# A change to a kernel

A Trainium2 kernel in raw Bass. Each change is traced through the code before it is run; then its result is given, and at the end why.

## The inputs

From the reference program:

~~~python
D_MODEL = 2048
BATCH = 1
SEQ = 256
DEPTH = 1
GLA_HEADS = 4
GLA_DK = 256
GLA_DV = 512
GLA_GATE_RANK = 16
GLA_GATE_TEMP = 16.0
GLA_CHUNK = 64
DSA_HEADS = 16
DSA_HEAD_DIM = 128
IDX_HEADS = 16
IDX_DIM = 64
DSA_TOPK = 256
DSA_QBLOCK = 128
MEM_LEN = 256
XATTN_HEADS = 4
XATTN_HEAD_DIM = D_MODEL // XATTN_HEADS
PEER_HEADS = 8
PEER_NKEYS = 128
PEER_NEXPERTS = PEER_NKEYS * PEER_NKEYS
PEER_KEY_DIM = 256
PEER_HALF = PEER_KEY_DIM // 2
PEER_TOPK = 16
PEER_BLOCK = 64
ROPE_THETA = 10000.0
RMS_EPS = 1e-6
IN_WIDTHS = (
    GLA_HEADS * GLA_DK,
    GLA_HEADS * GLA_DK,
    GLA_HEADS * GLA_DV,
    GLA_HEADS * GLA_DV,
    GLA_GATE_RANK,
    DSA_HEADS * DSA_HEAD_DIM,
    DSA_HEAD_DIM,
    DSA_HEAD_DIM,
    IDX_HEADS * IDX_DIM,
    IDX_DIM,
    IDX_HEADS,
    D_MODEL,
    D_MODEL,
)
IN_DIM = sum(IN_WIDTHS)
kernel_name = "hybrid_gla_dsa_peer_block"
_drawn_inputs = setup_inputs
def setup_inputs(seed: int = 0) -> dict:
    key = jax.random.key(seed)
    ks = jax.random.split(key, 24)
    f32 = jnp.float32
    D = D_MODEL
    L = DEPTH
    def nrm(k, shape, scale):
        return jax.random.normal(k, shape, f32) * scale
    def gain(k, shape):
        return 1.0 + 0.02 * jax.random.normal(k, shape, f32)
    return {
        "x": nrm(ks[0], (BATCH, SEQ, D), 1.0),
        "mem": nrm(ks[1], (BATCH, MEM_LEN, D), 1.0),
        "positions": jnp.broadcast_to(jnp.arange(SEQ, dtype=jnp.int32), (BATCH, SEQ)),
        "norm_mix_g": gain(ks[2], (L, D)),
        "w_in": nrm(ks[3], (L, D, IN_DIM), D ** -0.5),
        "gla_gate_w2": nrm(ks[4], (L, GLA_GATE_RANK, GLA_HEADS * GLA_DK), GLA_GATE_RANK ** -0.5),
        "gla_gate_b": nrm(ks[5], (L, GLA_HEADS * GLA_DK), 0.1),
        "gla_head_norm_g": gain(ks[6], (L, GLA_HEADS, GLA_DV)),
        "w_proj_gla": nrm(ks[7], (L, GLA_HEADS * GLA_DV, D), (GLA_HEADS * GLA_DV) ** -0.5),
        "w_proj_dsa": nrm(ks[8], (L, DSA_HEADS * DSA_HEAD_DIM, D), (DSA_HEADS * DSA_HEAD_DIM) ** -0.5),
        "w_out": nrm(ks[9], (L, D, D), D ** -0.5),
        "norm_x_g": gain(ks[10], (L, D)),
        "norm_mem_g": gain(ks[11], (L, D)),
        "w_xq": nrm(ks[12], (L, D, XATTN_HEADS * XATTN_HEAD_DIM), D ** -0.5),
        "w_xk": nrm(ks[13], (L, D, XATTN_HEADS * XATTN_HEAD_DIM), D ** -0.5),
        "w_xv": nrm(ks[14], (L, D, XATTN_HEADS * XATTN_HEAD_DIM), D ** -0.5),
        "w_xo": nrm(ks[15], (L, XATTN_HEADS * XATTN_HEAD_DIM, D), (XATTN_HEADS * XATTN_HEAD_DIM) ** -0.5),
        "norm_ffn_g": gain(ks[16], (L, D)),
        "peer_wq": nrm(ks[17], (L, D, PEER_HEADS * PEER_KEY_DIM), D ** -0.5),
        "peer_sub_keys": nrm(ks[18], (L, PEER_HEADS, 2, PEER_NKEYS, PEER_HALF), PEER_HALF ** -0.5),
        "peer_u": nrm(ks[19], (L, PEER_NEXPERTS, D), D ** -0.5),
        "peer_v": nrm(ks[20], (L, PEER_NEXPERTS, D), 0.5),
        "norm_final_g": gain(ks[21], (D,)),
    }
def setup_inputs(seed=0):
    import zlib
    import numpy as np
    out = dict(_drawn_inputs(seed))
    spreads = {}
    factors = {'gla_head_norm_g': 2.787,
     'norm_x_g': 4.819,
     'norm_mem_g': 3.886,
     'norm_final_g': 7.622,
     'norm_ffn_g': 5.867}
    for name, (base, spread) in spreads.items():
        noise = np.random.default_rng([zlib.crc32(name.encode()), seed]).standard_normal(out[name].shape)
        drawn = base * np.exp(spread * noise) if base else spread * noise
        out[name] = jnp.asarray(drawn.astype(out[name].dtype))
    for name, factor in factors.items():
        out[name] = (out[name] * factor).astype(out[name].dtype)
    return out
~~~

## The kernel

This version passes the check below. Parts that the changes do not touch are left out, as marked.

~~~python
from contextlib import ExitStack, contextmanager
import numpy as np
import concourse.bass as bass
from concourse import mybir
F32 = mybir.dt.float32
F32R = mybir.dt.float32r
I32 = mybir.dt.int32
U32 = mybir.dt.uint32
ALU = mybir.AluOpType
ACT = mybir.ActivationFunctionType
AX = mybir.AxisListType
P = 128
T = 256
TT = T // P
D = 2048
KT = D // P
# ... lines 17 to 25 left out
PEER_H, NKEYS, PTOP = 8, 128, 16
GROUPS = TT * PEER_H
RING = 8
BATCH = 4
VCOLS = D // 2
PLACES = 8
SPREAD = 16
# ... lines 33 to 49 left out
XO = XQ + 4
PQ = XO + 4
# ... lines 52 to 82 left out
class Chain:
    def __init__(self, eng, sem, apart):
        self.eng, self.sem, self.apart, self.base, self.n = eng, sem, apart, 0, 0
    def __call__(self, *steps):
        for ins in steps:
            ins.then_inc(self.sem, 1)
            self.n += 1
        self.apart(self.sem, self.base + self.n)
# ... lines 91 to 100 left out
        self.eng, self.met, self.value = eng, met, eng.alloc_register("wait_value")
# ... lines 102 to 111 left out
def hybrid_block(nc, a):
    ctx = ExitStack()
    sems = {}
    def sem(name):
        if name not in sems:
            sems[name] = ctx.enter_context(nc.semaphore(name))
        return sems[name]
    base = (nc.sbuf_base + 63) // 64 * 64
    K = 1024
    def sb(name, shape, at, dt=F32):
        return nc.alloc_sbuf_tensor_at("b_" + name, [P] + list(shape), dt, offset=base + int(at))[:]
    RAW, HI, LO, ACTV, ATTN, HT, SCR, MRG, WRK, SML = (0, 32 * K, 48 * K, 64 * K, 96 * K, 128 * K, 144 * K, 160 * K,
# ... lines 124 to 132 left out
    scr = sb("scr", [KT, T], SCR)
    merged = sb("merged", [KT, T], MRG)
    xN = sb("xN", [TT, D], MRG)
# ... lines 136 to 174 left out
    hN = sb("hN", [TT, D], WRK)
    xnN = sb("xnN", [TT, D], HT)
# ... lines 177 to 187 left out
    spread = sb("spread", [T, NKEYS], RAW)
    row_hot = sb("row_hot", [RING, NKEYS], MRG)
    col_hot = sb("col_hot", [SPREAD, NKEYS], MRG + 8 * K)
    e_hi = sb("e_hi", [2, BATCH, T], MRG, F32R)
    e_lo = sb("e_lo", [2, BATCH, T], MRG + 8 * K, F32R)
# ... lines 193 to 224 left out
    gsum = sb("gsum", [8], s2 + 96)
    stat = sb("stat", [8], s2 + 128)
# ... lines 227 to 248 left out
    def load_pair(sp, apart, p, sources):
        for c, (w, col) in enumerate(sources):
            rows = w.rearrange("(q k p) n -> q p k n", q=UQ, p=P)
            for q in range(UQ):
                apart(w_split, unit(p, c, q) - 2 * UQ + 1)
                sp.dma_start(raw[:, UQ * c + q], rows[q][:, :, bass.ds(col, CH)]).then_inc(w_landed[UQ * c + q], 16)
    def split_high(act, p, c):
        for q in range(UQ):
            act.wait_ge(w_landed[UQ * c + q], p * 16 + 16)
            wait(act, units_used, unit(p, c, q) - UQ + 1)
            act.activation(w_hi[:, q], raw[:, UQ * c + q], ACT.Copy).then_inc(w_high, 1)
    def split_low(dve, p, c):
        for q in range(UQ):
            dve.wait_ge(w_high, unit(p, c, q) + 1)
            dve.tensor_tensor(w_lo[:, q], raw[:, UQ * c + q], w_hi[:, q].bitcast(F32), ALU.subtract).then_inc(w_split, 1)
# ... lines 264 to 282 left out
    def evacuating(eng, split, p, evac, last=False):
        split(eng, p, 1)
        evac(p, 0)
        if not last:
            split(eng, p + 1, 0)
        evac(p, 1)
    def nothing(p, c):
# ... lines 290 to 296 left out
    def squares(eng, tag, src, quarters, on_activation=True):
        for q in quarters:
            k = slice(4 * q, 4 * q + 4)
            if on_activation:
                eng.activation(scr[:, k], src[:, k], ACT.Square).then_inc(sem("squares_activation"), 1)
            else:
                eng.tensor_tensor(scr[:, k], src[:, k], src[:, k], ALU.mult).then_inc(sem("squares_vector"), 1)
    def sum_tiles(dve, tag):
# ... lines 305 to 308 left out
        dve.tensor_reduce(rstd, scr.rearrange("p k t -> p t k"), AX.X, ALU.add).then_inc(sem("tile_sums"), 1)
# ... lines 310 to 312 left out
    def norm_root(act, tag):
        act.wait_ge(sem("norm_sums"), nth(NORMS, tag) + 1)
        act.activation(rstd, bank[6][:, 0:T], ACT.Sqrt, scale=1.0 / D, bias=const(EPSC)).then_inc(sem("norm_root"), 1)
    def norm_scale(dve, link, tag, src, row, quarters=range(4)):
# ... lines 317 to 326 left out
    def operand_high(act, tag, src, hi):
        for q in range(4):
            if tag in NORMS:
                normed(act, tag, q + 1)
            act.activation(hi[:, 4 * q:4 * q + 4], src[:, 4 * q:4 * q + 4], ACT.Copy).then_inc(sem("operand_high"), 1)
# ... lines 332 to 334 left out
    def operand_low(eng, tag, src, hi, lo, pool=False, quarters=range(4)):
        for q in quarters:
            if (q in LOW_BY_POOL[tag]) == pool:
                eng.wait_ge(sem("operand_high"), nth(OPERANDS, tag, 4) + q + 1)
                s = slice(4 * q, 4 * q + 4)
                eng.tensor_tensor(lo[:, s], src[:, s], hi[:, s].bitcast(F32), ALU.subtract
                                  ).then_inc(sem("operand_low_pool" if pool else "operand_low"), 1)
    def operand_ready(eng, tag, quarters=4):
        for pool in (False, True):
            n = sum((q in LOW_BY_POOL[tag]) == pool for q in range(quarters))
            if n:
                eng.wait_ge(sem("operand_low_pool" if pool else "operand_low"), lows_before(tag, pool) + n)
    TURNED = ("x", "mem")
    def turn_in(pe, tag, src, steps=range(8)):
        before = nth(TURNED, tag, 8)
        for j in steps:
            wait(pe, sem("copied_in"), before + j - 3 if j > 3 else 0)
            for k in range(2):
                for t in range(TT):
                    mm = pe.transpose(bank[2 + j % 4][:, k * T + t * P:k * T + (t + 1) * P],
                                      src[:, t, (2 * j + k) * P:(2 * j + k + 1) * P], ident)
            mm.then_inc(sem("turned_in"), 1)
    def copy_in(act, tag, dst, steps=range(8)):
        before = nth(TURNED, tag, 8)
        for j in steps:
            act.wait_ge(sem("turned_in"), before + j + 1)
            act.activation(dst[:, 2 * j:2 * j + 2], bank[2 + j % 4].rearrange("p (k t) -> p k t", k=2),
                           ACT.Copy).then_inc(sem("copied_in"), 1)
    def row_tile(k, first=False):
        return u_first[:, k - RING // 2] if first and RING // 2 <= k < RING else u_ring[:, k % RING]
    def over(eng, lo, hi, body):
        if hi - lo == 1:
            body(lo)
        else:
            with eng.Fori(lo, hi) as i:
                body(i)
    FIRST_DQ, LAST_DQ = 2 * DQ, 2 * GB - 1
    def chunk_in(s, lo, hi):
        return not isinstance(s, int) or lo <= s <= hi
    u_landed = [sem(f"u_landed{s}") for s in range(RING)]
    v_landed = [sem(f"v_landed{s}") for s in range(4)]
    w_in = a["w_in"][0]
    def square(name):
        return a[name][0]
    block = ctx.enter_context(nc.Block())
# ... lines 380 to 387 stand in the diff
            with sp.Fori(lo, hi) as i:
                load_pair(sp, apart, first + i, [(w, i * 2 * CH + col + c * CH) for c in range(2)])
        def gated(first, gate, w):
            with sp.Fori(0, 4) as i:
                load_pair(sp, apart, i * 2 + first, [(w_in, i * 2 * CH + COL[gate] + c * CH) for c in range(2)])
                load_pair(sp, apart, i * 2 + first + 1, [(w, i * 2 * CH + c * CH) for c in range(2)])
        stream(DQ, 0, 4, w_in, COL["d_q"])
        gated(GB, "gate_b", square("w_proj_dsa"))
        with sp.Fori(0, GLA_H) as h:
            load_pair(sp, apart, h * 3 + GL, [(w_in, h * DK + COL[n]) for n in ("g_q", "g_k")])
            load_pair(sp, apart, h * 3 + GL + 1, [(w_in, h * DV + COL["g_v"] + c * CH) for c in range(2)])
            load_pair(sp, apart, h * 3 + GL + 2, [(w_in, h * DV + COL["g_r"] + c * CH) for c in range(2)])
        gated(GA, "gate_a", square("w_proj_gla"))
        for first, name in ((XK, "w_xk"), (WO, "w_out"), (XV, "w_xv"), (XQ, "w_xq"), (XO, "w_xo"), (PQ, "peer_wq")):
            stream(first, 0, 4, square(name))
        sp.wait_ge(sem("dotted"), GROUPS * PTOP)
        v_rows = a["peer_v"][0]
        def load_values(b, first=False):
            for n in range(4 * BATCH):
                if not (first and n < 4):
                    apart(sem("v_split"), b * 4 * BATCH + (n - 3))
                rows = v_rows[bass.ds(b * 2 * BATCH * P + n // 2 * P, P)]
                sp.dma_start(v_raw[:, n % 4], rows[:, n % 2 * VCOLS:(n % 2 + 1) * VCOLS]).then_inc(v_landed[n % 4], 16)
        load_values(0, first=True)
        with sp.Fori(1, NKEYS // (2 * BATCH)) as b:
            load_values(b)
        sp.wait_ge(sem("v_split"), 2 * NKEYS - 2)
        sp.dma_start(gfin, a["norm_final_g"].partition_broadcast(P)).then_inc(sem("final_gain_landed"), 16)
        for t in range(TT):
            for n in range(4):
                sp.wait_ge(sem("out_ready"), 4 * t + n + 1)
                sp.dma_start(a["out"][0, t * P:(t + 1) * P, n * 512:(n + 1) * 512], hN[:, t, n * 512:(n + 1) * 512]
                             ).then_inc(sem("out_stored"), 16)
        sp.wait_ge(sem("out_stored"), 16 * TT * 4)
    @block.gpsimd
    def _(pool):
        apart = Apart(pool, sem("keep_ready"))
# ... lines 425 to 429 left out
        operand_low(pool, "x", scr, act_hi, act_lo, pool=True)
# ... lines 431 to 436 left out
        operand_low(pool, "mem", scr, act_hi, act_lo, pool=True)
        operand_low(pool, "merged", merged, att_hi, att_lo, pool=True)
        operand_low(pool, "h2", scr, att_hi, att_lo, pool=True)
        pool.wait_ge(sem("cross_scored"), XH)
        pool.dma_start(skN, a["peer_sub_keys"][0].rearrange("h s n d -> n (h s) d")).then_inc(sem("keys_landed"), 16)
        operand_low(pool, "h3", scr, att_hi, att_lo, pool=True)
        normed(pool, "h3")
        pool.wait_ge(sem("h_rows"), 8)
        for t in range(TT):
            pool.dma_start(xnN[:, t], a["norm_ffn_g"][0].partition_broadcast(P)).then_inc(sem("ffn_gain_landed"), 16)
        u_rows = a["peer_u"][0]
        def gather_rows(g, slot, early=False, chunk=None):
            pool.wait_ge(sem("routed"), g + 1)
            if not early:
                apart(sem("dotted"), g * PTOP + (1 - RING))
            pool.tensor_copy(stage_idx[:, slot], idx_all[:, bass.ds(g * PTOP, PTOP)]).then_inc(sem("idx_staged"), 1)
            apart(sem("idx_staged"), g + 1)
            for k in range(PTOP):
                if early and k == 0:
                    pool.wait_ge(units_used, unit(PQ, 0))
                if early and k == RING // 2:
                    pool.wait_ge(w_split, unit(END, 0))
                if early and k == RING + RING // 2:
                    pool.wait_ge(units_used, unit(END, 0))
                if not early or k >= RING:
                    apart(sem("dotted"), g * PTOP + (k - RING + 1))
# ... lines 463 to 473 stand in the diff
                    pool.wait_ge(sem("tables_turned"), c // PEER_H + 1)
                apart(sem("places_marked"), before)
                apart(sem("rows_marked"), before if count == SPREAD else 8 * SPREAD)
                pool.tensor_copy(stage_place, turned[:, :, bass.ds(c * SPREAD, SPREAD)]).then_inc(sem("place_staged"), 1)
                apart(sem("place_staged"), c + 1)
            for k in range(count) if part is None else range(4 * part, 4 * part + 4):
                if not isinstance(c, int) or c > 0:
                    apart(sem("token_spread"), c * SPREAD + (k + 1 - SPREAD))
                pool.tensor_scalar(col_hot[:, k], consts[:, C_IOTA:], stage_place[:, 1, k:k + 1], None, ALU.is_equal
                                   ).then_inc(sem("places_marked"), 1)
                if count == SPREAD:
                    if not isinstance(c, int) or c > 0 or k >= RING:
                        apart(sem("token_spread"), c * SPREAD + (k + 1 - RING))
                    pool.tensor_scalar(row_hot[:, k % RING], consts[:, C_IOTA:], stage_place[:, 0, k:k + 1],
                                       stage_place[:, 2, k:k + 1], ALU.is_equal, ALU.mult).then_inc(sem("rows_marked"), 1)
        gather_rows(0, 0, early=True)
        pool.wait_ge(sem("sims_ready"), PEER_H)
        gather_rows(1, 1)
# ... lines 492 to 505 stand in the diff
        for dst, src in ((gain_rows[G_MIX:G_X], a["norm_mix_g"][0].rearrange("(k p) -> k p", p=P)),
                         (gain_rows[G_X:G_MEM], a["norm_x_g"][0].rearrange("(k p) -> k p", p=P)),
                         (gain_rows[G_MEM:G_FFN], a["norm_mem_g"][0].rearrange("(k p) -> k p", p=P)),
                         (gain_rows[G_FFN:G_HEAD], a["norm_ffn_g"][0].rearrange("(k p) -> k p", p=P)),
                         (gain_rows[G_HEAD:G_BIAS], a["gla_head_norm_g"][0].rearrange("h (k p) -> (h k) p", p=P)),
# ... lines 511 to 517 stand in the diff
                          w_in[:, COL[name]:COL[name] + w].rearrange("(k p) n -> p k n", p=P)).then_inc(sem("small_landed"), 16)
        copy_in(act, "x", hT)
        act.wait_ge(sem("copied_in"), 8)
        squares(act, "x", hT, (0, 2))
        act.wait_ge(sem("gains_turned"), 1)
        act.activation(gains, bank[7][:, 0:G_ROWS], ACT.Copy).then_inc(sem("gains_ready"), 1)
        norm_root(act, "x")
        split_high(act, 0, 0)
        operand_high(act, "x", scr, act_hi)
# ... lines 527 to 529 left out
        def swap_halves(src, w, done):
            for s in range(0, P, w):
                o = s ^ w
                ins = act.activation(swap[s:s + w, 0:src.shape[1]], src[o:o + w], ACT.Copy)
            ins.then_inc(done, 1)
        act.wait_ge(sem("small_done"), 5)
        operand_ready(act, "x")
# ... lines 537 to 539 left out
        act.activation(vdN, bank[4][:, 0:TT * DH].rearrange("p (t d) -> p t d", t=TT), ACT.Copy)
        act.activation(idx_w, bank[5][:, 0:TT * IDX_H].rearrange("p (t h) -> p t h", t=TT), ACT.Copy, scale=IDX_H ** -0.5)
        act.activation(g_low[0:RANK], bank[7][0:RANK, 0:T], ACT.Copy).then_inc(sem("small_copied"), 1)
# ... lines 543 to 548 left out
        def dsa_exp(j, par):
            for hh in range(2):
                n = 2 * par + hh
                act.wait_ge(sem("dsa_max"), j * 2 + hh + 1)
                for t, (lo, hi) in enumerate(((0, 1), (1, 3))):
                    ins = act.activation(probs[:, n, lo:hi], probs[:, n, lo:hi], ACT.Exp,
                                         bias=negmax[:, 2 * n + t:2 * n + t + 1], accum_out=psums[:, 2 * n + t:2 * n + t + 1])
                ins.then_inc(sem("dsa_exp"), 1)
        def dsa_copy_turned(j, par):
            for hh in range(2):
                n = 2 * par + hh
                act.wait_ge(sem("dsa_turned"), j * 2 + hh + 1)
                act.activation(probs[:, n], bank[2 + n][:, 0:3 * P].rearrange("p (b t) -> p b t", b=3), ACT.Copy
# ... lines 562 to 574 left out
        def swap_queries(p, c):
# ... lines 576 to 579 left out
            swap_halves(proj[c], (IDX_D if chunk_in(s, 0, FIRST_DQ - 1) and isinstance(s, int) else DH) // 2, sem("swapped"))
# ... lines 581 to 592 left out
        def gate_step(first, gate_evac=sigmoid_gate):
# ... lines 594 to 610 left out
        def gla_head(h):
# ... lines 612 to 618 left out
            def evac_qk(p, c):
# ... lines 620 to 622 left out
                act.activation((qg, kg)[c], proj[c], ACT.Copy, scale=(DK ** -0.5, 1.0)[c]).then_inc(bank_free[c], 1)
            def evac_v(p, c):
                multiplied(act, p, c)
                act.activation(vg[:, :, c * CH:(c + 1) * CH], proj[c], ACT.Copy).then_inc(bank_free[c], 1)
# ... lines 627 to 647 left out
            act.activation(att_hi[:, bass.ds(h * 4, 4)], onorm, ACT.Copy).then_inc(sem("gla_high"), 1)
# ... lines 649 to 671 left out
        def copy_out(dst, lead):
            def evac(p, c):
                multiplied(act, p, c)
                act.activation(dst(p - lead, c), proj[c], ACT.Copy).then_inc(bank_free[c], 1)
            return evac
        def run(first, lo, hi, evac):
            over(act, lo, hi, lambda i: evacuating(act, split_high, i + first, evac))
# ... lines 679 to 689 left out
        evacuating(act, split_high, XV + 2, copy_out(values_at, XV))
        operand_high(act, "h2", scr, att_hi)
        run(XV, 3, 4, copy_out(values_at, XV))
        operand_ready(act, "h2")
        def cross_exp(h):
            act.wait_ge(sem("cross_max"), h + 1)
            for t in range(TT):
                n = 2 * (h % 2) + t
                ins = act.activation(px[:, h % 2, t], bank[2 + h % 2][:, t * T:(t + 1) * T], ACT.Exp, scale=XD ** -0.5,
                                     bias=negmax[:, n:n + 1], accum_out=psums[:, n:n + 1])
            ins.then_inc(sem("cross_exp"), 1)
        def cross_copy_turned(h):
            act.wait_ge(sem("cross_turned"), h + 1)
            act.activation(pxT[:, h % 2], bank[4 + h % 2].rearrange("p (m t) -> p m t", m=2), ACT.Copy
                           ).then_inc(sem("cross_probsT"), 1)
        def cross_high(h):
            act.wait_ge(sem("cross_out"), h + 1)
            for n in range(2):
                ins = act.activation(act_hi[:, 4 * h + 2 * n:4 * h + 2 * n + 2], bank[6 + n].rearrange("p (e t) -> p e t", e=2),
                                     ACT.Copy)
            ins.then_inc(sem("cross_high"), 1)
        for h in range(XH):
            def evac(p, c, h=h):
                multiplied(act, p, c)
                wait(act, sem("cross_scored"), h - 1)
                act.activation(qx[:, h % 2, 2 * c:2 * c + 2], proj[c], ACT.Copy).then_inc(bank_free[c], 1)
                if c == 0:
                    if h >= 2:
                        cross_high(h - 2)
                    if h >= 1:
                        cross_exp(h - 1)
                elif h >= 1:
                    cross_copy_turned(h - 1)
            evacuating(act, split_high, XQ + h, evac)
# ... lines 724 to 727 left out
        run(XO, 0, 4, nothing)
        act.wait_ge(bank_free[1], PQ)
        squares(act, "h3", hT, (0, 2))
        for j in range(8):
            act.wait_ge(sem("rows_turned"), j + 1)
            act.activation(hN[:, j // 4, (j % 4) * 512:(j % 4 + 1) * 512], bank[2 + j % 4], ACT.Copy).then_inc(sem("h_rows"), 1)
        norm_root(act, "h3")
        operand_high(act, "h3", scr, att_hi)
        for n in range(4):
# ... lines 737 to 747 stand in the diff
            def evac(p, c):
# ... lines 749 to 755 stand in the diff
                for t in range(TT):
                    dst = sims[:, bass.ds(i * 2 + (t * PEER_H + c), 1)].rearrange("p g s n -> p (g s) n")
                    ins = act.activation(dst, view[:, :, t], ACT.Copy)
                ins.then_inc(sem("sims_ready"), 1)
        act.wait_ge(sem("keys_ready"), 4)
        def gate_exp(g):
            act.wait_ge(sem("cands_ready"), g + 1)
            act.activation(egate, cv, ACT.Exp, bias=stat[:, 4:5], accum_out=stat[:, 5:6]).then_inc(sem("gate_exped"), 1)
        def spread_out(c):
            for m in range(SPREAD // 4):
                act.wait_ge(sem("token_spread"), c * SPREAD + 4 * m + 4)
                act.activation(spread[:, bass.ds(c * SPREAD + 4 * m, 4)], bank[m % 2].rearrange("p (t i) -> p t i", t=4),
                               ACT.Copy).then_inc(sem("spread_copied"), 1)
        def turned_tables(t):
            act.wait_ge(sem("tables_in_bank"), t + 1)
            act.activation(turned[:, :, t * P:(t + 1) * P], bank[0][:, 0:3 * P].rearrange("p (n t) -> p n t", n=3), ACT.Copy
                           ).then_inc(sem("tables_turned"), 1)
        def expert_gelu(g):
# ... lines 774 to 793 stand in the diff
        peer_pair(PQ + 2, 2)
        gate_exp(1)
        peer_pair(PQ + 3, 3, last=True)
        expert_gelu(0)
        gate_exp(2)
        with act.Fori(1, 8) as g:
            expert_gelu(g)
# ... lines 801 to 821 stand in the diff
        ins.then_inc(sem("out_squares"), 1)
        act.wait_ge(sem("out_summed"), 1)
        act.activation(stat[:, 6:8], stat[:, 6:8], ACT.Sqrt, scale=1.0 / D, bias=const(EPSC)).then_inc(sem("out_root"), 1)
# ... lines 825 to 832 stand in the diff
        norm_sum(pe, "x")
        pe.wait_ge(sem("small_landed"), 16 * 6)
        pe.wait_ge(sem("copied_in"), 8)
        pe.wait_ge(sem("gains_ready"), 1)
        def small(out, lhs, rhs):
            for k in range(KT):
                normed(pe, "x", k // 4 + 1)
                mm = pe.matmul(out, lhs(k), rhs(k), start=(k == 0), stop=(k == KT - 1))
            return mm
        small(bank[2][:, 0:T], lambda k: small_w[:, k, 0:P], lambda k: scr[:, k]).then_inc(sem("small_done"), 1)
        small(bank[3][:, 0:T], lambda k: small_w[:, k, P:2 * P], lambda k: scr[:, k]).then_inc(sem("small_done"), 1)
        for t in range(TT):
            mm = small(bank[4][:, t * DH:(t + 1) * DH], lambda k: scr[:, k, t * P:(t + 1) * P],
                       lambda k: small_w[:, k, 2 * P:3 * P])
        mm.then_inc(sem("small_done"), 1)
        for t in range(TT):
            mm = small(bank[5][:, t * IDX_H:(t + 1) * IDX_H], lambda k: scr[:, k, t * P:(t + 1) * P],
                       lambda k: small_w[:, k, 3 * P:3 * P + IDX_H])
        mm.then_inc(sem("small_done"), 1)
        small(bank[7][0:RANK, 0:T], lambda k: small_w[:, k, 3 * P + IDX_H:], lambda k: scr[:, k]).then_inc(sem("small_done"), 1)
        operand_ready(pe, "x")
        def index_scores(s):
# ... lines 855 to 858 left out
            for h in range(4 * s, 4 * s + 4):
                wait(pe, sem("idx_relued"), h - 3)
                c, n, x = s % 2, h // 2 % 2, slice(IDX_D * (h % 2), IDX_D * (h % 2 + 1))
# ... lines 862 to 864 left out
        def dsa_logits(j, par):
            if isinstance(j, int) and j < 2:
                pe.wait_ge(sem("idx_relued"), IDX_H)
            pe.wait_ge(sem("roped"), j + (FIRST_DQ + 1))
            for hh in range(2):
                q, b = qbuf[:, par, hh], bank[2 + 2 * par + hh]
                pe.matmul(b[:, 0:P], q[:, 0:P], kdT[:, 0:P], start=True, stop=True)
                pe.matmul(b[:, P:3 * P], q[:, P:T], kdT, start=True, stop=True).then_inc(sem("dsa_logits"), 1)
        def dsa_turn(j, par):
            for hh in range(2):
                n = 2 * par + hh
# ... lines 876 to 982 left out
        def run(first, lo, hi, hi_op, lo_op, tokens_out=False):
            def step(i):
                for c in range(2):
                    multiply(pe, i + first, c, hi_op, lo_op, tokens_out)
            over(pe, lo, hi, step)
# ... lines 988 to 1035 left out
        pe.wait_ge(bank_free[1], PQ)
# ... lines 1037 to 1053 left out
        def peer_pair(i):
# ... lines 1055 to 1058 left out
            for c in range(2):
                pe.wait_ge(bank_free[c], i + PQ + 1)
# ... lines 1061 to 1070 left out
        def turn_tables(t):
            pe.wait_ge(sem("weights_ready"), (t + 1) * PEER_H)
            wait(pe, sem("spread_copied"), t * P // 4)
# ... lines 1074 to 1077 left out
        def spread_weights(c, first=False, shared=False):
            for k in range(SPREAD):
                if k % 4 == 0 and not (first and k < 8):
                    pe.wait_ge(sem("spread_copied"), c * (SPREAD // 4) + (k // 4 - 1))
                if not shared:
                    pe.wait_ge(sem("places_marked"), c * SPREAD + k + 1)
                elif k < PLACES:
                    pe.wait_ge(sem("places_marked"), c * PLACES + (8 * (SPREAD - PLACES) + k + 1))
                elif k % 4 == 0:
                    pe.wait_ge(sem("more_places"), c * ((SPREAD - PLACES) // 4) + ((k - PLACES) // 4 + 1 - 2 * (SPREAD - PLACES)))
                if shared:
                    pe.wait_ge(sem("rows_ready"), c * SPREAD + (k + 1 - P))
                else:
                    pe.wait_ge(sem("rows_marked"), c * SPREAD + k + 1)
# ... lines 1092 to 1097 left out
        def values(b, last=False):
            for n in range(4 * BATCH):
                if n % (2 * BATCH) == 0:
                    pe.wait_ge(sem("e_split"), b * 2 + (n // (2 * BATCH) + 1))
                pe.wait_ge(sem("v_split"), b * 4 * BATCH + n + 1)
                slot, i, v = n // (2 * BATCH), n // 2 % BATCH, n % 2
# ... lines 1104 to 1109 left out
                mm.then_inc(sem("v_used"), 1)
        pe.wait_ge(sem("sims_ready"), PEER_H)
        seed(range(2, 8))
        turn_tables(0)
        spread_weights(0, first=True)
# ... lines 1115 to 1119 left out
        pe.wait_ge(sem("spread_copied"), T // 4)
# ... lines 1121 to 1125 left out
    def _(dve):
        link = Chain(dve, sem("vector_step"), Apart(dve, sem("ones_ready")))
# ... lines 1128 to 1238 left out
        def branch_b(i):
            def merge_b(p, c):
                multiplied(dve, p, c)
                dve.tensor_tensor(merged[:, bass.ds(i * 4 + 2 * c, 2)], proj[c], sg[:, c], ALU.mult).then_inc(bank_free[c], 1)
# ... lines 1243 to 1256 left out
        dve.scalar_tensor_tensor(out=ge.rearrange(flat), in0=gz.rearrange(flat), scalar=-1.0, in1=gz.rearrange(flat),
                                 op0=ALU.mult, op1=ALU.max).then_inc(sem("gate_abs"), 1)
# ... lines 1259 to 1261 left out
        link(dve.scalar_tensor_tensor(out=gz.rearrange(flat), in0=gz.rearrange(flat), scalar=0.0, in1=ge.rearrange(flat),
                                      op0=ALU.min, op1=ALU.subtract))
# ... lines 1264 to 1271 left out
        def gla_head(h):
            def level_diff(lev):
# ... lines 1274 to 1276 left out
                dve.tensor_tensor(decay[lev % 2].rearrange(blocks, m=2 * m), c, c[:, :, m - 1:m].broadcast_to([P, T // m, 2 * m]),
                                  ALU.subtract).then_inc(sem("gla_diff"), 1)
# ... lines 1279 to 1290 left out
            def levels_added(lo, hi):
                for lev in range(lo, hi):
# ... lines 1293 to 1299 left out
                    if lev == 1:
                        dve.tensor_tensor(attn[:, 0:3:2], src, m, ALU.mult).then_inc(sem("gla_added"), 1)
                        continue
                    dve.tensor_tensor(masked, src, m, ALU.mult).then_inc(sem("gla_added"), 1)
# ... lines 1304 to 1330 left out
            dve.tensor_tensor(onorm, onorm, swish, ALU.mult).then_inc(sem("gla_gated"), 1)
            dve.wait_ge(sem("gla_high"), h + 1)
            o = bass.ds(h * 4, 4)
            dve.tensor_tensor(att_lo[:, o], onorm, att_hi[:, o].bitcast(F32), ALU.subtract).then_inc(sem("gla_operand"), 1)
# ... lines 1335 to 1337 left out
        def merge_a(i):
            def evac(p, c):
                multiplied(dve, p, c)
                link(dve.tensor_tensor(sg[:, c], proj[c], sg[:, c], ALU.mult))
                m = merged[:, bass.ds(i * 4 + 2 * c, 2)]
                dve.tensor_tensor(m, m, sg[:, c], ALU.add).then_inc(bank_free[c], 1)
# ... lines 1344 to 1359 left out
        def run(first, lo, hi, evac=None):
            def step(i):
                def add_residual(p, c):
                    multiplied(dve, p, c)
                    r = hT[:, bass.ds(i * 4 + 2 * c, 2)]
                    dve.tensor_tensor(r, r, proj[c], ALU.add).then_inc(bank_free[c], 1)
                evacuating(dve, split_low, i + first, evac or add_residual)
            over(dve, lo, hi, step)
        run(XK, 0, 4, nothing)
        run(WO, 0, 4)
        run(XV, 0, 1, nothing)
        sum_tiles(dve, "h2")
        run(XV, 1, 2, nothing)
        norm_scale(dve, link, "h2", hT, G_X, range(2))
        split_low(dve, XV + 2, 1)
        norm_scale(dve, link, "h2", hT, G_X, range(2, 4))
        split_low(dve, XV + 3, 0)
        run(XV, 3, 4, nothing)
        def cross_max(h):
            dve.wait_ge(sem("cross_scored"), h + 1)
            m = negmax[:, 2 * (h % 2):2 * (h % 2) + 2]
            link(dve.tensor_reduce(m, bank[2 + h % 2].rearrange("p (t m) -> p t m", t=TT), AX.X, ALU.max))
            dve.tensor_scalar(m, m, -(XD ** -0.5), None, ALU.mult).then_inc(sem("cross_max"), 1)
        def cross_probs(h):
            n = 2 * (h % 2)
            dve.wait_ge(sem("cross_exp"), h + 1)
            link(dve.reciprocal(prec[:, n:n + 2], psums[:, n:n + 2]))
            for t in range(TT):
                ins = dve.tensor_scalar(px[:, h % 2, t], px[:, h % 2, t], prec[:, n + t:n + t + 1], None, ALU.mult)
            ins.then_inc(sem("cross_probs"), 1)
        def cross_low(h):
            dve.wait_ge(sem("cross_high"), h + 1)
            for n in range(2):
                o = slice(4 * h + 2 * n, 4 * h + 2 * n + 2)
                ins = dve.tensor_tensor(act_lo[:, o], bank[6 + n].rearrange("p (e t) -> p e t", e=2), act_hi[:, o].bitcast(F32),
                                        ALU.subtract)
            ins.then_inc(sem("cross_operand"), 1)
        for h in range(XH):
# ... lines 1398 to 1403 left out
            evacuating(dve, split_low, XQ + h, attend)
# ... lines 1405 to 1407 left out
        cross_low(XH - 1)
        run(XO, 0, 4)
        dve.wait_ge(bank_free[1], PQ)
        squares(dve, "h3", hT, (1, 3), on_activation=False)
        sum_tiles(dve, "h3")
        norm_scale(dve, link, "h3", hT, G_FFN, range(2))
        for q in (2, 3):
# ... lines 1415 to 1427 stand in the diff
                 *[dve.match_replace(rest, v[:, 0:8], src, TAKEN) for v, i, src, rest in rows])
            link(*[dve.max(v[:, 8:16], rest) for v, i, src, rest in rows])
            link(*[dve.max_index(i[:, 8:16], v[:, 8:16], rest) for v, i, src, rest in rows])
        wide = [P, PTOP, PTOP]
        iota = consts[:, C_IOTA:C_IOTA + PTOP].unsqueeze(1).broadcast_to(wide)
        def route(g):
            at = bass.ds(g * PTOP, PTOP)
            link(dve.tensor_copy(sc, sims[:, bass.ds(g, 1)].rearrange("p g s n -> p (g s) n")))
# ... lines 1436 to 1441 left out
            dve.tensor_scalar(stat[:, 4:5], cv[:, 0:1], -1.0, None, ALU.mult).then_inc(sem("cands_ready"), 1)
            link(dve.tensor_scalar(cpart[:, 0], ci, 4, None, ALU.logical_shift_right),
                 dve.tensor_scalar(cpart[:, 1], ci, PTOP - 1, None, ALU.bitwise_and))
# ... lines 1445 to 1448 left out
            link(*[dve.tensor_tensor(hot[s], hot[s], tif[:, s].unsqueeze(1).broadcast_to(wide), ALU.mult) for s in range(2)])
            link(*[dve.tensor_reduce(isel_all[:, s, at], hot[s], AX.X, ALU.add) for s in range(2)])
            dve.scalar_tensor_tensor(out=idx_all[:, at], in0=isel_all[:, 0, at], scalar=float(NKEYS), in1=isel_all[:, 1, at],
                                     op0=ALU.mult, op1=ALU.add).then_inc(sem("routed"), 1)
            dve.wait_ge(sem("gate_exped"), g + 1)
            link(dve.reciprocal(stat[:, 5:6], stat[:, 5:6]))
            link(dve.tensor_scalar(gates_all[:, at], egate, stat[:, 5:6], None, ALU.mult))
        def dot_rows(g, t):
            for k in range(PTOP):
                dve.wait_ge(u_landed[k % RING], g * 32 + (k // RING + 1) * 16)
                u = row_tile(k, first=isinstance(g, int) and g == 0)
                dve.tensor_tensor_reduce(u, u, xnN[:, t], 1.0, 0.0, ALU.mult, ALU.add, dots[:, k:k + 1]
                                         ).then_inc(sem("dotted"), 1)
        def weigh(g):
            at = bass.ds(g * PTOP, PTOP)
            dve.wait_ge(sem("gelu_ready"), g + 1)
            dve.tensor_tensor(w_all[:, at], gelu, gates_all[:, at], ALU.mult).then_inc(sem("weights_ready"), 1)
        def mark_rows(c):
            if isinstance(c, int):
                dve.wait_ge(sem("tables_turned"), TT)
            for k in range(SPREAD):
                if k == PLACES:
                    dve.wait_ge(sem("token_spread"), c * SPREAD)
                    for j in range(PLACES, SPREAD, 4):
                        dve.tensor_tensor(col_hot[:, j:j + 4], consts[:, C_IOTA:].unsqueeze(1).broadcast_to([P, 4, NKEYS]),
                                          turned[:, 1, bass.ds(c * SPREAD + j, 4)].unsqueeze(2).broadcast_to([P, 4, NKEYS]),
                                          ALU.is_equal).then_inc(sem("more_places"), 1)
                dve.wait_ge(sem("token_spread"), c * SPREAD + (k + 1 - RING))
# ... lines 1477 to 1498 stand in the diff
        dot_rows(0, 0)
        dve.wait_ge(sem("sims_ready"), PEER_H)
        route(2)
        weigh(0)
        with link.loop(1, 8, ROUTE_PER) as g:
            dot_rows(g, 0)
# ... lines 1505 to 1510 left out
            dot_rows(g, 1)
            route(g + 2)
            weigh(g)
        for g in (14, 15):
            dot_rows(g, 1)
            weigh(g)
# ... lines 1517 to 1526 stand in the diff
                                      gsum[:, 7:8]))
        dve.wait_ge(sem("out_squares"), 1)
        dve.tensor_reduce(stat[:, 6:8], gsum.rearrange("p (t n) -> p t n", t=TT), AX.X, ALU.add).then_inc(sem("out_summed"), 1)
        dve.wait_ge(sem("out_root"), 1)
        link(dve.reciprocal(stat[:, 0:2], stat[:, 6:8]))
        dve.wait_ge(sem("final_gain_landed"), 16)
        for t in range(TT):
            for n in range(4):
                c = slice(n * 512, (n + 1) * 512)
                dve.scalar_tensor_tensor(out=hN[:, t, c], in0=bank[4 * t + n], scalar=stat[:, t:t + 1], in1=gfin[:, c],
                                         op0=ALU.mult, op1=ALU.mult).then_inc(sem("out_ready"), 1)
# ... lines 1538 to 1544 left out
def kernel(**inputs):
# ... lines 1546 to 1551 left out
    args["out"] = nc.dram_tensor("out_0", (1, T, D), F32, kind="ExternalOutput").ap()
# ... lines 1553 to 1555 left out
~~~

## The check

Each version is built for the chip and then run in the instruction-level simulator with its race detector on. The run must end, and the outputs must be finite and agree with the reference within bounds. A version can fail by a data race, a semaphore race, a deadlock, NaN or inf, wrong values, a read of memory that it has not written, or a refusal by the build. The simulator fills memory that was never written with NaN and refuses most reads of bytes that still belong to an earlier tile.

## Change 1, to the kernel above

~~~diff
--- before.py
+++ after.py
@@ -380,8 +380,10 @@
     @block.sync
     def _(sp):
         apart = Apart(sp, w_split)
-        sp.dma_start(xN, a["x"][0].rearrange("(t p) d -> p t d", p=P)).then_inc(sem("x_landed"), 16)
-        sp.wait_ge(sem("x_landed"), 16)
+        for half in range(2):
+            d = slice(half * D // 2, (half + 1) * D // 2)
+            sp.dma_start(xN[:, :, d], a["x"][0, :, d].rearrange("(t p) d -> p t d", p=P)).then_inc(sem(f"x_landed{half}"), 16)
+        sp.wait_ge(sem("x_landed1"), 16)
         for i in range(2):
             load_pair(sp, apart, IQ + i, [(w_in, COL["i_q"] + (2 * i + c) * CH) for c in range(2)])
         def stream(first, lo, hi, w, col=0):
@@ -463,11 +465,11 @@
                 pool.indirect_dma_start(row_tile(k, early), None, u_rows,
                                         bass.IndirectOffsetOnAxis(ap=stage_idx[:, slot, k:k + 1], axis=0)
                                         ).then_inc(u_landed[k % RING], 16)
-                if chunk is not None and isinstance(g, int) and g == PEER_H:
-                    if k > 8 and k % 2:
-                        mark_places(chunk, 0, part=k // 2 - 4)
-                elif chunk is not None and k % 4 == 3:
-                    mark_places(chunk, chunk * SPREAD, part=k // 4)
+                if chunk is not None and k % 4 == 3:
+                    if k > PTOP // 2:
+                        mark_places(chunk + 1, (chunk + 1) * SPREAD, part=k // 4 - 2)
+                    elif not isinstance(g, int) or g > PEER_H:
+                        mark_places(chunk, chunk * SPREAD, part=k // 4 + 2)
         def mark_places(c, before, count=SPREAD, part=None):
             if not part:
                 if isinstance(c, int) and c % PEER_H == 0:
@@ -492,14 +494,29 @@
         with pool.Fori(1, 4) as i:
             for s in range(2):
                 gather_rows(i * 2 + s, s)
-        gather_rows(8, 0, chunk=0)
-        gather_rows(9, 1, chunk=1)
+        gather_rows(8, 0, chunk=-1)
+        gather_rows(9, 1, chunk=0)
         with pool.Fori(0, 3) as i:
             for n in range(2):
-                gather_rows(i * 2 + (10 + n), n, chunk=i * 2 + (2 + n))
+                gather_rows(i * 2 + (10 + n), n, chunk=i * 2 + (1 + n))
+        for part in (2, 3):
+            mark_places(7, 7 * SPREAD, part=part)
         mark_places(8, 8 * SPREAD, PLACES)
         with pool.Fori(9, GROUPS) as c:
             mark_places(c, c * PLACES + 8 * (SPREAD - PLACES), PLACES)
+        def split_weights(b, slot, first=False):
+            if not first:
+                apart(sem("v_used"), b * 2 * BATCH - 2 * BATCH)
+            w = spread[:, :, bass.ds(b * BATCH, BATCH)].rearrange("p t i -> p i t")
+            pool.tensor_copy(e_hi[:, slot], w).then_inc(sem("e_high"), 1)
+            apart(sem("e_high"), b + 1)
+            pool.tensor_tensor(e_lo[:, slot], w, e_hi[:, slot].bitcast(F32), ALU.subtract).then_inc(sem("e_split"), 1)
+        pool.wait_ge(sem("spread_copied"), T // 4)
+        for slot in range(2):
+            split_weights(slot, slot, first=True)
+        with pool.Fori(1, NKEYS // (2 * BATCH)) as b:
+            for slot in range(2):
+                split_weights(b * 2 + slot, slot)
     @block.scalar
     def _(act):
         act.dma_start(consts, a["consts"]).then_inc(sem("consts_landed"), 16)
@@ -511,7 +528,7 @@
                          (gain_rows[G_BIAS:G_ROWS], a["gla_gate_b"][0].rearrange("(k p) -> k p", p=P)),
                          (pos_i, a["positions"][0].partition_broadcast(P))):
             act.dma_start(dst, src).then_inc(sem("gains_landed"), 16)
-        act.wait_ge(sem("x_landed"), 16)
+        act.wait_ge(sem("x_landed1"), 16)
         for dst, name, w in ((0, "i_k", IDX_D), (IDX_D, "i_k", IDX_D), (P, "d_k", DH), (2 * P, "d_v", DH), (3 * P, "i_w", IDX_H),
                              (3 * P + IDX_H, "g_low", RANK)):
             act.dma_start(small_w[:, :, dst:dst + w],
@@ -737,11 +754,12 @@
             act.wait_ge(sem("keys_turned"), n + 1)
             act.activation(skT[:, 4 * n:4 * n + 4], bank[2 + n].rearrange("p (g n) -> p g n", g=4), ACT.Copy
                            ).then_inc(sem("keys_ready"), 1)
+        split_high(act, PQ, 1)
+        operand_ready(act, "h3")
         for t in range(TT):
             act.wait_ge(sem("h_rows"), 8)
-            operand_ready(act, "h3")
-            act.activation(scr.rearrange("p k t -> p (k t)")[:, t * D:(t + 1) * D], hN[:, t], ACT.Square, accum_out=gsum[:, t:t + 1]
-                           ).then_inc(sem("row_squares"), 1)
+            act.activation(scr.rearrange("p k t -> p (k t)")[:, t * D:(t + 1) * D], hN[:, t], ACT.Square,
+                           accum_out=gsum[:, t:t + 1]).then_inc(sem("row_squares"), 1)
         act.wait_ge(sem("row_squares"), 2)
         act.activation(stat[:, 0:2], gsum[:, 0:2], ACT.Sqrt, scale=1.0 / D, bias=const(EPSC)).then_inc(sem("row_root"), 1)
         def peer_pair(p, i, last=False):
@@ -749,7 +767,12 @@
                 multiplied(act, p, c)
                 wait(act, sem("peer_scored"), i * 2 - 2 + c + 1)
                 act.activation(qp[:, c], proj[c], ACT.Copy).then_inc(bank_free[c], 1)
-            evacuating(act, split_high, p, evac, last)
+            if i > 0:
+                split_high(act, p, 1)
+            evac(p, 0)
+            if not last:
+                split_high(act, p + 1, 0)
+            evac(p, 1)
             for c in range(2):
                 act.wait_ge(sem("peer_scored"), i * 2 + c + 1)
                 view = bank[2 + c].rearrange("p (s t n) -> p s t n", s=2, t=TT)
@@ -774,20 +797,12 @@
             act.wait_ge(sem("dotted"), g * PTOP + PTOP)
             wait(act, sem("weights_ready"), g)
             act.activation(gelu, dots, ACT.Gelu_apprx_tanh).then_inc(sem("gelu_ready"), 1)
-        def split_weights_high(b, slot):
-            act.activation(e_hi[:, slot], spread[:, :, bass.ds(b * BATCH, BATCH)].rearrange("p t i -> p i t"), ACT.Copy
-                           ).then_inc(sem("e_high"), 1)
-        def values_high(b, first=False, last=False):
+        def values_high(b, first=False):
             for n in range(4 * BATCH):
                 act.wait_ge(v_landed[n % 4], b * 64 + (n // 4 + 1) * 16)
                 if not (first and n < 2):
                     act.wait_ge(sem("v_used"), b * 4 * BATCH + (n - 1))
                 act.activation(v_hi[:, n % 2], v_raw[:, n % 4], ACT.Copy).then_inc(sem("v_high"), 1)
-                if n % (2 * BATCH) == 3 and not (last and n > 4):
-                    par = n // (2 * BATCH)
-                    if not (first and par == 0):
-                        act.wait_ge(sem("v_used"), b * 4 * BATCH + par * 2 * BATCH)
-                    split_weights_high(b * 2 + (par + 1), 1 - par)
         peer_pair(PQ, 0)
         peer_pair(PQ + 1, 1)
         gate_exp(0)
@@ -801,21 +816,19 @@
             gate_exp(g + 2)
         turned_tables(0)
         with act.Fori(8, 14) as g:
-            spread_out(g - 8)
             expert_gelu(g)
             gate_exp(g + 2)
-        for g in (14, 15):
             spread_out(g - 8)
-            expert_gelu(g)
+        expert_gelu(14)
+        spread_out(6)
+        spread_out(7)
+        expert_gelu(15)
         turned_tables(1)
         with act.Fori(8, GROUPS) as c:
             spread_out(c)
-        act.wait_ge(sem("spread_copied"), T // 4)
-        split_weights_high(0, 0)
         values_high(0, first=True)
-        with act.Fori(1, NKEYS // (2 * BATCH) - 1) as b:
+        with act.Fori(1, NKEYS // (2 * BATCH)) as b:
             values_high(b)
-        values_high(NKEYS // (2 * BATCH) - 1, last=True)
         for n in (0, 1, 4, 5, 2, 3, 6):
             act.wait_ge(sem("v_used"), 2 * NKEYS - 1 + n % 4 // 2)
             ins = act.activation(hN[:, n // 4, n % 4 * 512:(n % 4 + 1) * 512], bank[n], ACT.Square, accum_out=gsum[:, n:n + 1])
@@ -825,8 +838,9 @@
     @block.tensor
     def _(pe):
         pe.wait_ge(sem("consts_landed"), 16)
-        pe.wait_ge(sem("x_landed"), 16)
-        turn_in(pe, "x", xN)
+        for half in range(2):
+            pe.wait_ge(sem(f"x_landed{half}"), 16)
+            turn_in(pe, "x", xN, range(4 * half, 4 * half + 4))
         pe.wait_ge(sem("gains_landed"), 16 * 7)
         pe.transpose(bank[7][:, 0:G_ROWS], gain_rows[0:G_ROWS], ident[0:G_ROWS, 0:G_ROWS]).then_inc(sem("gains_turned"), 1)
         pe.wait_ge(sem("ones_ready"), 1)
@@ -1415,13 +1429,13 @@
             operand_low(dve, "h3", scr, att_hi, att_lo, quarters=(q - 2,))
             norm_scale(dve, link, "h3", hT, G_FFN, (q,))
         operand_low(dve, "h3", scr, att_hi, att_lo, quarters=(2, 3))
-        dve.wait_ge(sem("row_root"), 1)
-        link(dve.reciprocal(stat[:, 2:4], stat[:, 0:2]))
-        dve.wait_ge(sem("ffn_gain_landed"), 16 * TT)
-        for t in range(TT):
-            ins = dve.scalar_tensor_tensor(out=xnN[:, t], in0=hN[:, t], scalar=stat[:, 2 + t:3 + t], in1=xnN[:, t],
-                                           op0=ALU.mult, op1=ALU.mult)
-        link(ins)
+        def norm_rows(t):
+            if t == 0:
+                dve.wait_ge(sem("row_root"), 1)
+                link(dve.reciprocal(stat[:, 2:4], stat[:, 0:2]))
+                dve.wait_ge(sem("ffn_gain_landed"), 16 * TT)
+            link(dve.scalar_tensor_tensor(out=xnN[:, t], in0=hN[:, t], scalar=stat[:, 2 + t:3 + t], in1=xnN[:, t], op0=ALU.mult,
+                                          op1=ALU.mult))
         def top16(*rows):
             link(*[dve.max(v[:, 0:8], src) for v, i, src, rest in rows])
             link(*[dve.max_index(i[:, 0:8], v[:, 0:8], src) for v, i, src, rest in rows],
@@ -1477,22 +1491,19 @@
                 token = bass.ds(c * SPREAD + k, 1)
                 dve.tensor_scalar(row_hot[:, k % RING], consts[:, C_IOTA:], turned[:, 0, token], turned[:, 2, token],
                                   ALU.is_equal, ALU.mult).then_inc(sem("rows_ready"), 1)
-        def split_weights_low(b, slot):
-            dve.wait_ge(sem("e_high"), b + 1)
-            dve.tensor_tensor(e_lo[:, slot], spread[:, :, bass.ds(b * BATCH, BATCH)].rearrange("p t i -> p i t"),
-                              e_hi[:, slot].bitcast(F32), ALU.subtract).then_inc(sem("e_split"), 1)
-        def values_low(b, last=False):
+        def values_low(b):
             for n in range(4 * BATCH):
                 dve.wait_ge(sem("v_high"), b * 4 * BATCH + n + 1)
                 dve.tensor_tensor(v_lo[:, n % 2], v_raw[:, n % 4], v_hi[:, n % 2].bitcast(F32), ALU.subtract
                                   ).then_inc(sem("v_split"), 1)
-                if n % (2 * BATCH) == 3 and not (last and n > 4):
-                    par = n // (2 * BATCH)
-                    split_weights_low(b * 2 + (par + 1), 1 - par)
-        run(PQ, 0, 2, nothing)
+        run(PQ, 0, 1, nothing)
+        norm_rows(0)
+        run(PQ, 1, 2, nothing)
         dve.wait_ge(sem("sims_ready"), 1)
         route(0)
-        run(PQ, 2, 3, nothing)
+        split_low(dve, PQ + 2, 1)
+        norm_rows(1)
+        split_low(dve, PQ + 3, 0)
         dve.wait_ge(sem("sims_ready"), 2)
         route(1)
         evacuating(dve, split_low, PQ + 3, nothing, last=True)
@@ -1517,10 +1528,8 @@
         mark_rows(8)
         with dve.Fori(9, GROUPS) as c:
             mark_rows(c)
-        split_weights_low(0, 0)
-        with dve.Fori(0, NKEYS // (2 * BATCH) - 1) as b:
+        with dve.Fori(0, NKEYS // (2 * BATCH)) as b:
             values_low(b)
-        values_low(NKEYS // (2 * BATCH) - 1, last=True)
         dve.wait_ge(sem("v_used"), 2 * NKEYS)
         link(dve.tensor_copy(hN[:, 1, 3 * 512:], bank[7]))
         link(dve.tensor_tensor_reduce(hN[:, 1, 3 * 512:], hN[:, 1, 3 * 512:], hN[:, 1, 3 * 512:], 1.0, 0.0, ALU.mult, ALU.add,
~~~

### Trace

1. Hunks in order.
 - sync: `xN` loads in two column halves on `x_landed0`/`x_landed1`.
 - pool `gather_rows`: place marking is shifted by half a chunk (`stage_place`, `col_hot`, `row_hot`).
 - pool tail: calls with `chunk=-1` and `chunk=0`, leftover parts 2 and 3 of chunk 7, and a new `split_weights` (`e_hi`, `e_lo`, `e_high`, `e_split`, `v_used`).
 - scalar: waits on `x_landed1`; `split_high(act, PQ, 1)` moves ahead of the row squares; `operand_ready` leaves the loop; `peer_pair` is unrolled by hand; the weight split goes; `spread_out` follows `expert_gelu`.
 - tensor: `turn_in` runs in two ranges.
 - vector: `norm_rows(t)` is placed among the PQ pairs; `split_weights_low` goes.

2. Input halves. `slice(half * D // 2, (half + 1) * D // 2)` gives 0:1024 and 1024:2048. Steps j = 0..3 read columns up to (2·3+1+1)·128 = 1024, so the first half suffices; PE waits on `x_landed1` before j = 4..7. Could completion order mislead? The Trainium skill's DMA page says two DMAs are not ordered by queue, but each half has its own semaphore and PE waits for 16 on both. The scalar and sync waits on `x_landed1` guard none of the `xN` bytes. The `copied_in` waits use j, which continues 4..7. Closed.

3. Scalar `split_high(act, PQ, 1)` early. It waits `units_used` for PE's work on (PQ, 0). Does PE's work need something issued later by scalar? PE needs `w_split` for (PQ,0), produced at the end of vector's `run(XO, 0, 4)`; the h3 operands, whose highs are issued before; and keys, whose `keys_ready` copies precede. Some PE lines there are left out, but `row_squares` and `row_root` are printed only with scalar and vector waiters. In vector's order the h3 lows precede `norm_rows`. No cycle in the printed lines.

4. `scr` overwritten by the row squares. The readers are the h3 highs on scalar and the h3 lows on pool and vector, which wait for those highs; `operand_ready(act, "h3")` stands before the loop and so before both t. Closed.

5. Unit order of the PQ split. Scalar: (PQ,1), then in `peer_pair(PQ,0)` with i = 0 no extra split, evac 0, (PQ+1,0), evac 1. For i = 1: (PQ+1,1), (PQ+2,0); i = 2: (PQ+2,1), (PQ+3,0); i = 3: (PQ+3,1). Vector: `run(PQ,0,1)` gives (PQ,1),(PQ+1,0); `run(PQ,1,2)` gives (PQ+1,1),(PQ+2,0); then (PQ+2,1), (PQ+3,0), and the last `evacuating` gives (PQ+3,1). The same eight minus the earlier (PQ,0), in one order.

6. `norm_rows`. `norm_rows(0)` waits `row_root`, which scalar issues before `peer_pair(PQ,0)`. But vector first does `split_low` of (PQ+1,0), whose high comes inside that `peer_pair`, after evac(PQ,0). That evac needs PE only, and (PQ,1) is already split by vector. No cycle. `norm_rows(1)` reads `stat[:, 3:4]` after `route(0)`; printed route lines write `stat[:, 4:5]` and `stat[:, 5:6]`, and lines 1436-1441 are left out. Its sources `hN[:, 1]` and the gain in `xnN[:, 1]` keep their places. After `routed` = 1 pool may start `gather_rows(0)`, whose rows land in `u_ring`/`u_first`; their addresses are left out, but `dot_rows` reads `xnN` beside ring rows, so the two cannot share bytes. The two `link` calls each wait for completion, before `dot_rows(0, 0)`.

7. Place marking by hand. g = 8, chunk = -1: k = 3 and 7 fail both tests; k = 11 calls `mark_places(0, 0, part=0)`, k = 15 part 1. g = 9, chunk 0: k = 3 part 2, k = 7 part 3, then chunk 1 parts 0 and 1 with before = 16. g = 12, chunk 3: parts 2,3 of 3, then 0,1 of 4 with before = 64. g = 15, chunk 6: parts 2,3 of 6, then 0,1 of 7; the tail adds parts 2,3 of 7. Each chunk gets 16 places in order. `stage_place` is replaced only at part 0, after `places_marked` and `rows_marked` reach before, when all 16·c are done. `place_staged` reaches c+1 in order. Chunk 0 is an int at k = 11, so the `tables_turned` wait is kept; that needs groups 0..7 only, whose rows are all gathered.

8. Does the new scalar order deadlock? Iteration g = 8: gelu(8) needs `dotted` 144; gather(8) with marks of tokens 0..7 needs no token spread. Gate(10) then lets route(10) finish. `spread_out(0)` needs tokens 8..15, marked in gather(9) at k = 3 and 7, where the gather needs `dotted` 9·16+7-7 = 144: met. Rows at k = 15 need `token_spread` 8, which PE reaches without copies, and PE's k = 8 and 12 need `spread_copied` 1 and 2, which scalar supplies. Chunk 1 part 1 at gather(9) k = 15 needs `token_spread` 16: met by then. So gelu(9) at `dotted` 160 can follow.

9. Last trips. g = 13: `spread_out(5)` needs gather(14) k = 7, `dotted` 224: met. gelu(14) needs gather(14) whole, with chunk 6 part 1 at `token_spread` 96: PE finished chunk 5 as its copies ran. `spread_out(6)` needs gather(15) k = 7, `dotted` 240: met. `spread_out(7)` needs chunk 7 whole, after gather(15) k = 15, at `dotted` 248; vector reaches `dot_rows(15)` because weigh(14) has its gelu(14). Gelu(15) may therefore come last. `turn_tables(1)` then waits `weights_ready` 16 and `spread_copied` 32, both reached. Closed.

10. Handoff to vector for chunk 8. `mark_rows(8)` at k = 0 waits `token_spread` 121 before rewriting `row_hot` slot 0; the `more_places` block waits 128. Pool's chunk 7 marks precede those spreads through `places_marked`/`rows_marked`. `mark_places(8, 128, 8)` waits both counts at 128. Closed.

11. `split_weights` against `row_hot`/`col_hot`, which share MRG. Pool waits `spread_copied` 64 = T//4; the last copy waits `token_spread` 256, so every hot read and write is behind it. RAW on `e_hi` within pool: the GPSIMD page warns that consecutive Pool instructions do not synchronise cores; `apart(sem("e_high"), b + 1)` waits anyway. WAR: chunk b replaces b-2, last used at `v_used` 8(b-1); the line gives b·8-8. For b = 2 that is 8, for b = 31 it is 240. The total is 2+15·2 = 32 chunks, and PE's last `e_split` wait is 15·2+2 = 32. Both `e_high` and `e_split` now have one incrementing engine.

12. Legality: all SBUF, 3-D patterns, no PSUM, which GpSimd cannot touch. Pool already writes F32R lows through `operand_low`. The F32R output of `tensor_copy` on pool is new; the Trainium skill does not say how it rounds. `e_lo` subtracts what was stored, so a rounded high keeps the sum.

13. Removed waits. Scalar's `spread_copied` wait protected its own read of `spread`; pool has it now. `v_hi` writes begin after `v_landed`, hence after `dotted` 256, and after `spread_out` waited for the last token. `values_low` needs only `v_high`, whose increments run to 256. v loop: `values_high` waits `v_used` n-1, PE waits `e_split`, pool waits `v_used` two chunks back; the first two chunks need nothing from it. PE's final waits get 256. Closed.

14. Weighing. No cycle, overlap or miscount appears. The riskiest new access is pool writing `e_hi` over the hot tables and over slots PE reads, closed by `pool.wait_ge(sem("spread_copied"), T // 4)` and `apart(sem("v_used"), b * 2 * BATCH - 2 * BATCH)`. Residual doubt lies in left-out route lines and pool's F32R copy. The forecast is a pass.

Verdict before the run: it passes the check (chance of passing: 85 in 100).

### Result

The version passed the check.

## Why change 1 passed

A near version failed with a semaphore race:

~~~text
SemaphoreRace: PE (I-5472) waits for semaphore $125 x_landed >= 16, which can be met by SP (I-160) (incremented it to 16) and also by SP (I-161) (incremented it to 32): on hardware the wait may pass after either.
~~~

From that version to this one:

~~~diff
--- before.py
+++ after.py
@@ -381,7 +381,8 @@
     def _(sp):
         apart = Apart(sp, w_split)
-        for d in (slice(0, D // 2), slice(D // 2, D)):
-            sp.dma_start(xN[:, :, d], a["x"][0, :, d].rearrange("(t p) d -> p t d", p=P)).then_inc(sem("x_landed"), 16)
-        sp.wait_ge(sem("x_landed"), 32)
+        for half in range(2):
+            d = slice(half * D // 2, (half + 1) * D // 2)
+            sp.dma_start(xN[:, :, d], a["x"][0, :, d].rearrange("(t p) d -> p t d", p=P)).then_inc(sem(f"x_landed{half}"), 16)
+        sp.wait_ge(sem("x_landed1"), 16)
         for i in range(2):
             load_pair(sp, apart, IQ + i, [(w_in, COL["i_q"] + (2 * i + c) * CH) for c in range(2)])
@@ -506,5 +507,5 @@
         def split_weights(b, slot, first=False):
             if not first:
-                apart(sem("v_used"), b * 2 * BATCH - 2 * 2 * BATCH)
+                apart(sem("v_used"), b * 2 * BATCH - 2 * BATCH)
             w = spread[:, :, bass.ds(b * BATCH, BATCH)].rearrange("p t i -> p i t")
             pool.tensor_copy(e_hi[:, slot], w).then_inc(sem("e_high"), 1)
@@ -528,5 +529,5 @@
                          (pos_i, a["positions"][0].partition_broadcast(P))):
             act.dma_start(dst, src).then_inc(sem("gains_landed"), 16)
-        act.wait_ge(sem("x_landed"), 32)
+        act.wait_ge(sem("x_landed1"), 16)
         for dst, name, w in ((0, "i_k", IDX_D), (IDX_D, "i_k", IDX_D), (P, "d_k", DH), (2 * P, "d_v", DH), (3 * P, "i_w", IDX_H),
                              (3 * P + IDX_H, "g_low", RANK)):
@@ -839,5 +840,5 @@
         pe.wait_ge(sem("consts_landed"), 16)
         for half in range(2):
-            pe.wait_ge(sem("x_landed"), 16 * (half + 1))
+            pe.wait_ge(sem(f"x_landed{half}"), 16)
             turn_in(pe, "x", xN, range(4 * half, 4 * half + 4))
         pe.wait_ge(sem("gains_landed"), 16 * 7)
~~~

The two halves of `xN` are two DMAs in flight together, and PE starts turning after only the first. That holds because each half counts on its own semaphore: `.then_inc(sem(f"x_landed{half}"), 16)`, met by `pe.wait_ge(sem(f"x_landed{half}"), 16)` before `range(4 * half, 4 * half + 4)`. The first four steps read columns up to 1024, exactly the first half.

The near version put both DMAs on `x_landed`, and PE waited for `16 * (half + 1)`. The message names that PE wait, `x_landed >= 16`, and the two SP increments I-160 and I-161 that can meet it. The Trainium skill's DMA page states the rule: increments arrive per engine, so two DMAs sharing a semaphore can fill the count before either has landed fully.

The near version also differs in `split_weights`, which waited `b * 2 * BATCH - 2 * 2 * BATCH`. Chunk 2 would wait for 0, although its slot is free only at `v_used` 8; the passing line `b * 2 * BATCH - 2 * BATCH` gives 8. The message does not reach that line; its effect was not run.

On a chip. No chip run of this version is shown, and a pass in the simulator leaves that open.

The trace in hindsight. The forecast was right. Step 2 decided the input halves by naming a separate semaphore for each; step 11 decided the reuse of `e_hi` and `e_lo`, with 8 at b = 2 and 240 at b = 31.

Step 9 is false where it says "gelu(14) needs gather(14) whole, with chunk 6 part 1 at `token_spread` 96". The last row's `indirect_dma_start` at k = 15 is issued before part 1, so only part 0 stands ahead of it, at `token_spread` 92.

Steps 3 and 6 rested partly on left-out PE lines, route lines and buffer addresses. The run settles, for the checker, the doubts over the route lines and Pool's F32R copy.

To carry over. When one load is split into several DMAs so that a consumer can start on the first part, check that each part has its own semaphore, or that a later part's increment is ordered after the consumer's wait or after the increments that the wait counts, since otherwise a partial count on a shared one does not say which part landed. When a double-buffered write moves to another engine, recompute the slot-reuse wait for the first reused slot.
